# A change to a kernel

A Trainium2 kernel in raw Bass. Each change is traced through the code before it is run; then its result is given, and at the end why.

## The inputs

From the reference program:

~~~python
D_MODEL = 2048
BATCH = 1
SEQ = 512
DEPTH = 1
N_MIXERS = 4
N_SWA = (DEPTH + 3) // N_MIXERS
N_RWKV = (DEPTH + 2) // N_MIXERS
N_MLSTM = (DEPTH + 1) // N_MIXERS
N_FOX = DEPTH // N_MIXERS
SWA_HEAD_DIM = 64
SWA_HEADS = D_MODEL // SWA_HEAD_DIM
SWA_KV_HEADS = SWA_HEADS // 8
SWA_GROUP = SWA_HEADS // SWA_KV_HEADS
SWA_WIDTH = SWA_HEADS * SWA_HEAD_DIM
SWA_KV_WIDTH = SWA_KV_HEADS * SWA_HEAD_DIM
SWA_IN = 2 * SWA_WIDTH + 2 * SWA_KV_WIDTH
SWA_WINDOW = 128
SWA_BLOCK = 128
REL_BUCKETS = 32
REL_MAX_DIST = 128
RWKV_HEAD_DIM = 64
RWKV_HEADS = D_MODEL // RWKV_HEAD_DIM
RWKV_DECAY_LORA = 96
RWKV_AAA_LORA = 96
RWKV_N_MIX = 6
MLSTM_HEADS = 8
MLSTM_V_DIM = D_MODEL // MLSTM_HEADS
MLSTM_QK_DIM = MLSTM_V_DIM // 2
MLSTM_QK_WIDTH = MLSTM_HEADS * MLSTM_QK_DIM
MLSTM_V_WIDTH = MLSTM_HEADS * MLSTM_V_DIM
MLSTM_IN = 2 * MLSTM_QK_WIDTH + 3 * MLSTM_V_WIDTH + 2 * MLSTM_HEADS
MLSTM_CHUNK = 128
FOX_HEAD_DIM = 64
FOX_HEADS = D_MODEL // FOX_HEAD_DIM
FOX_BLOCK = 128
def setup_inputs(seed=0):
    out = dict(first_inputs(seed))
    for name, value in second_inputs(seed + 1).items():
        if name != "x":
            out[name + "_2"] = value
    return out
def setup_inputs(seed=0):
    import zlib
    import numpy as np
    out = dict(_drawn_inputs(seed))
    spreads = {}
    factors = {'swa_norm': 4.499,
     'swa_q_gain': 8.0,
     'swa_k_gain': 8.0,
     'swa_sinks': 8.0,
     'norm_w_2': 3.905,
     'q_norm_w_2': 8.0,
     'k_norm_w_2': 7.46,
     'lambda_q1_2': 4.056,
     'lambda_k1_2': 2.952,
     'subln_w_2': 8.0}
    for name, (base, spread) in spreads.items():
        noise = np.random.default_rng([zlib.crc32(name.encode()), seed]).standard_normal(out[name].shape)
        drawn = base * np.exp(spread * noise) if base else spread * noise
        out[name] = __import__('jax').numpy.asarray(drawn.astype(out[name].dtype))
    for name, factor in factors.items():
        out[name] = (out[name] * factor).astype(out[name].dtype)
    return out
~~~

## The kernel

This version passes the check below. Parts that the changes do not touch are left out, as marked.

~~~python
import math
from contextlib import ExitStack
import numpy as np
import concourse.bass as bass
from concourse import mybir
P = 128
TOK = 512
META = 16
ALL = META + TOK
D = 2048
KC = D // P
NB = TOK // P
QTR = KC // 4
POINTS = 8
HEADS, KV, HD = 32, 4, 64
SWA_K = HEADS * HD
SWA_V = SWA_K + KV * HD
SWA_GATE = SWA_V + KV * HD
UNITS = 4
BUCKETS, MAX_DIST = 32, 128
REL_COLS = 3 * P - 1
REL_PITCH = 4 * P
# ... lines 23 to 39 left out
def shape_constants():
# ... lines 41 to 46 left out
    before = (k < m).astype(f)
# ... lines 48 to 59 left out
    dist = 2 * P - 1 - np.arange(REL_COLS)
# ... lines 61 to 66 left out
    outside = np.broadcast_to(np.where(inside, 0, MASKED).astype(f), (HEADS, REL_COLS))
    return {"c_mats": mats, "c_rope": np.stack([cos, sin]), "c_causal": causal, "c_strict": strict,
            "c_rel": np.stack([onehot, np.ascontiguousarray(outside)])}
def build(nc, x, rel_bias, norm1, w_in1, q_gain1, k_gain1, sinks, w_out1, meta, norm2, w_in2, q_gain2, k_gain2,
          lq1, lk1, lq2, lk2, subln, w_out2, c_mats, c_rope, c_causal, c_strict, c_rel, rel_rows, x1, out):
    with ExitStack() as ctx:
        def sb(name, shape, dt=F32, scope=ctx):
            return scope.enter_context(nc.sbuf_tensor(name, shape, dt))
# ... lines 75 to 84 left out
        ident, head_ones, ones, before = (mats[:, i, :] for i in range(4))
# ... lines 86 to 103 left out
        relw = sb("relw", [BUCKETS, HEADS], scope=rel)
        relc = sb("relc", [BUCKETS, 2, REL_COLS], scope=rel)
        relb = sb("relb", [HEADS, REL_COLS], scope=rel)
        rel.close()
        p1 = sb("p1", [P, 4, 2 * P], scope=one)
        rel_end = sb("rel_end", [P, 160], scope=one)
        sink = sb("sink", [P, 2, HEADS], scope=one)
        sink_u = sb("sink_u", [P, 2, 2, 2], scope=one)
        bias = sb("bias", [P, 2, 2, 2 * P], scope=one)
        kh2 = sb("kh2", [P, KV, TOK], F32R, scope=one)
        kl2 = sb("kl2", [P, KV, TOK], F32R, scope=one)
        v2 = sb("v2", [P, KV, NB, 2, HD], scope=one)
# ... lines 116 to 161 left out
        S = ps("S", [P, 2, TOK])
# ... lines 163 to 176 left out
        rel_mm, rel_ok, rel_out = sem("rel_mm"), sem("rel_ok"), sem("rel_out")
# ... lines 178 to 184 left out
        a_ev = sem("a_ev")
# ... lines 186 to 207 left out
        b_z, b_abs, b_e, b_ln, b_sp, b_lk, b_c, b_a, b_pv, b_zero, b_sum, b_kh, b_kl, b_lh, b_ll, b_out = (
            sem("b_" + n) for n in ("z", "abs", "e", "ln", "sp", "lk", "c", "a", "pv", "zero", "sum", "kh", "kl", "lh", "ll",
                                    "out"))
        exact_ok = sem("exact_ok")
        def after(eng, s, value):
            if not isinstance(value, int) or value > 0:
# ... lines 214 to 219 left out
        x1_v = bass.AP(tensor=x1.tensor, offset=0, ap=[[TOK, P], [P * TOK, KC], [1, TOK]])
        out_v = out.rearrange("(t p) n -> p t n", p=P)
        ds = bass.ds
# ... lines 223 to 226 left out
        DF_PV = {9 + 4 * j: j for j in range(NB)}
        DF_EXP = {2 + 2 * n: n for n in range(2 * NB)}
        DF_W = {5 + 4 * j: j for j in range(NB)}
        DF_PT = {8 + 4 * j: j for j in range(NB)}
        SB_Z = {1 + 4 * n: n for n in range(NB + 1)}
        SB_LK = {2 + 4 * n: n for n in range(NB + 1)}
        SB_C = {5 + 4 * n: n for n in range(NB + 1)}
        SB_SPLIT = {3 + 4 * n: n for n in range(NB + 1)}
        SB_LATER = {7 + 4 * n: n for n in range(NB)}
        SB_A = {6 + 4 * n: n for n in range(NB + 1)}
        SB_PV = {8 + 4 * n: n for n in range(NB + 1)}
        SWA_S = {3: 0, 5: 1, 7: 2, 9: 3}
        SWA_T = {7: 0, 9: 1, 11: 2, 13: 3}
        SWA_PV = {8: 0, 10: 1, 12: 2, 14: 3}
        def sb_tile(n):
            if n < NB:
                t = NB - 1 - n
                return P, META + P * t, P * t
            return META, 0, 0
        block = ctx.enter_context(nc.Block())
        @block.sync
        def _(sp):
            def weights(tile, slot, w_v, col):
                for part, s in enumerate((raw_in[slot], raw_late[slot])):
                    c = slice(part * KC // 2, part * KC // 2 + KC // 2)
                    after(sp, w_lo, 4 * (tile - 2) + 2 * part + 2)
                    sp.dma_start(raw[:, slot, c, :], w_v[:, c, ds(col, P)]).then_inc(s, 16)
            sp.dma_start(mats[:, :, :], c_mats.rearrange("k p m -> p k m")).then_inc(mats_in, 16)
            def x_columns(t):
                sp.dma_start(rows[:, :, TOK * t:TOK * t + TOK], x_v[:, :, TOK * t:TOK * t + TOK]).then_inc(x_in[t], 16)
            def kv_weights(g):
                after(sp, w_lo, 4 * (g - 2) + 4)
                for half, col in enumerate((SWA_K, SWA_V)):
                    sp.dma_start(raw[:, g % 2, :, HD * half:HD * half + HD],
                                 w1_v[:, :, col + HD * g:col + HD * g + HD]).then_inc(raw_in[g % 2], 16)
            x_columns(0)
            kv_weights(0)
            for t in range(1, NB):
# ... lines 265 to 274 stand in the diff
                weights(T_UNIT + 2 * u + 1, 1, w1_v, SWA_GATE + P * (4 * g + i))
            for g in range(KV):
                unit_loads(0, g)
            for i in range(1, UNITS):
                for g in range(KV):
                    unit_loads(i, g)
            def out_loads(first, w_v, residual, store):
                def tile(i, half):
                    c = 2 * i + half
                    weights(first + c, half, w_v, P * c)
                    residual(c, i, half)
                for half in range(2):
                    tile(0, half)
                with sp.Fori(1, KC // 2) as i:
                    for half in range(2):
                        tile(i, half)
                        store(2 * i + half - 2, half)
            def x_tile(c, i, half):
                if isinstance(c, int) and c == 0:
                    sp.wait_ge(a_out, 8 * UNITS)
                after(sp, r_t, c - 1)
                sp.dma_start((chain_sq if half else chain_raw)[:, 0:TOK].rearrange("p (t n) -> p t n", t=NB),
                             x_v[:, :, ds(P * c, P)]).then_inc(r_in[half], 16)
            def x1_store(c, half):
                sp.wait_ge(x1_sum, c + 1)
                sp.dma_start(x1_v[:, ds(c, 1), :].rearrange("p a n -> p (a n)"),
                             mixed[:, ds(c, 1), :].rearrange("p a n -> p (a n)")).then_inc(x1_out, 16)
            def x1_tile(c, i, half):
                if isinstance(c, int) and c == 0:
                    sp.wait_ge(d_out, N2)
                    sp.wait_ge(b_out, N2)
                after(sp, y_raw, c - 1)
                sp.dma_start((chain_sq if half else chain_raw)[:, 0:TOK],
                             x1_v[:, ds(c, 1), :].rearrange("p a n -> p (a n)")).then_inc(y_in[half], 16)
            def out_store(c, half):
                sp.wait_ge(y_sum, c + 1)
                sp.dma_start(out_v[:, :, ds(P * c, P)],
                             (gate_raw if half else gate_e)[:, :].rearrange("p (t n) -> p t n", t=NB)).then_inc(y_out[half], 16)
            def head_load(h, ti):
                weights(T_HEAD + 8 * h + ti, ti % 2, w2_v, TILES2[ti][1] + P * h)
            out_loads(T_OUT1, wo1_v, x_tile, x1_store)
            head_load(0, 0)
            head_load(0, 1)
            for half in range(2):
                x1_store(KC - 2 + half, half)
            for ti in range(2, len(TILES2)):
                if ti != SBQ:
                    head_load(0, ti)
            with sp.Fori(1, N2) as h:
                for ti in range(len(TILES2)):
                    if ti != SBQ:
                        head_load(h, ti)
            sp.wait_ge(x1_out, 16 * KC)
            out_loads(T_OUT2, wo2_v, x1_tile, out_store)
            for half in range(2):
                out_store(KC - 2 + half, half)
            for half in range(2):
                sp.wait_ge(y_out[half], 16 * (KC // 2))
        @block.gpsimd
        def _(pool):
            for col, g in enumerate((q_gain1, k_gain1, q_gain2, k_gain2)):
                for half in range(2):
                    pool.dma_start(gains[HD * half:HD * half + HD, col:col + 1],
                                   g.rearrange("(p a) -> p a", a=1)).then_inc(c_in, 16)
            pool.dma_start(gains[:, 4:5], subln.rearrange("(p a) -> p a", a=1)).then_inc(c_in, 16)
            pool.dma_start(sink[:, 1, :], sinks.rearrange("(a n) -> a n", a=1).broadcast_to([P, HEADS])).then_inc(c_in, 16)
            pool.dma_start(relw[:, :], rel_bias).then_inc(c_in, 16)
            pool.dma_start(relc[:, :, :], c_rel.rearrange("k p m -> p k m")).then_inc(c_in, 16)
            def bias_rows(i, g):
                after(pool, a_neg, 8 * (4 * i + g - 1))
# ... lines 345 to 350 stand in the diff
            def sinks_of(i, g):
                u = 4 * i + g
                after(pool, a_es, 8 * (u - 1))
                pool.tensor_copy(sink_u[:, g % 2, :, :], sink[:, :, ds(8 * g + 2 * i, 2)]).then_inc(sinku_ok, 1)
            for g in range(KV):
                if g:
                    bias_rows(0, g)
                sinks_of(0, g)
            for i in range(1, UNITS):
                for g in range(KV):
                    bias_rows(i, g)
                    sinks_of(i, g)
            pool.wait_ge(a_out, 8 * UNITS)
            pool.dma_start(metar[:, :], meta).then_inc(m_in, 16)
            pool.dma_start(strict, c_strict.rearrange("k p m -> p k m")).then_inc(m_in, 16)
            for n, v in enumerate((lq1, lk1, lq2, lk2)):
                pool.dma_start(lamv[:, n, :], v.rearrange("(a n) -> a n", a=1).broadcast_to([P, HD])).then_inc(m_in, 16)
            pool.dma_start(rope[:, :, :], c_rope.rearrange("k p m -> p k m")).then_inc(c2_in, 16)
            pool.dma_start(causal[:, :], c_causal).then_inc(c2_in, 16)
            def sb_query_weights(h):
                after(pool, w_lo, 4 * (T_HEAD + 8 * h + SBQ - 2) + 4)
                pool.dma_start(raw[:, 0, :, :], w2_v[:, :, ds(P * h, P)]).then_inc(sbq_in, 16)
            sb_query_weights(0)
            with pool.Fori(1, N2) as h:
                sb_query_weights(h)
        @block.tensor
        def _(pe):
            def product(dst, slot, k, cols, last, chunk_done):
                for n, (w, v) in enumerate(((wh, xh), (wh, xl), (wl, xh))):
                    for d, (a, b) in zip(dst, cols):
                        mm = pe.matmul(d, w[:, slot, k, :], v[:, k, a:b], start=(k == 0 and n == 0),
                                       stop=(k == KC - 1 and n == 2))
                if last:
                    mm.then_inc(tile_done, 1)
                elif chunk_done:
                    mm.then_inc(chunk_done, 1)
            def gemm(tile, slot, dst, cols, at_point, chunk_ready=None, chunk_done=None):
                for k in range(KC):
# ... lines 389 to 396 left out
            SPLIT = [(0, ALL // 2), (ALL // 2, ALL)]
            def x_bank(c):
                return S[:, c % 2, :] if c % 4 < 2 else G[:, c % 4, :]
            def x_transpose_in(c):
                if c % 4 == 0:
                    pe.wait_ge(x_in[c // 4], 16)
                if c >= 4:
                    pe.wait_ge(x_lo, c - 3)
                for t in range(NB):
                    mm = pe.transpose(x_bank(c)[:, P * t:P * t + P], rows[:, t, P * c:P * c + P], ident)
                mm.then_inc(t_done, 1)
            def next_chunk(k):
                pe.wait_ge(x_lo, k + 1)
                if k + 4 < KC:
                    x_transpose_in(k + 4)
            pe.wait_ge(mats_in, 16)
            pe.wait_ge(gain_in, 16 * 2)
            pe.transpose(T[:, 0:2 * KC], gain_rows, ident[0:2 * KC, 0:2 * KC]).then_inc(gain_t, 1)
            for c in range(4):
                x_transpose_in(c)
            def first_factors():
                pe.wait_ge(diag_ok, NB)
                for t in range(NB):
                    mm = pe.matmul(O[:, P * t:P * t + P], ones, diag[:, t, :], start=True, stop=True)
                mm.then_inc(rs1_mm, 1)
                pe.wait_ge(c_in, 16 * 12)
                pe.wait_ge(gain_ok, 1)
                pe.matmul(T[0:HEADS, 0:REL_COLS], relw[:, :], relc[:, 0, :], start=True, stop=True).then_inc(rel_mm, 1)
            def kv_stat_of(g):
                pe.wait_ge(kv_raw, g + 1)
                pe.matmul(G[:, g, :], head_ones, chain_sq[:, 0:TOK], start=True, stop=True).then_inc(kv_stat, 1)
            def kv_transpose(g):
                if g:
                    pe.wait_ge(kv_v, g)
                else:
                    pe.wait_ge(rel_ok, 1)
                for t in range(NB):
                    mm = pe.transpose(T[:, P * t:P * t + P], chain_raw[:, P * t:P * t + P], ident)
# ... lines 435 to 445 stand in the diff
                gemm(T_KV + g, g % 2, [G[:, g, :]], PLAIN, at_point, next_chunk if g == 0 else None)
            def swa_stat(u):
                after(pe, q_sq, u + 1)
                after(pe, a_pT, 4 * u)
                for j in range(NB):
                    mm = pe.matmul(G[:, 2, 2 * j:2 * j + 2], chain_sq[:, P * j:P * j + P], head_ones[:, 0:P:HD],
                                   start=True, stop=True)
                mm.then_inc(q_stat, 1)
            def swa_scores(u, g, j):
                a, width = (0, P) if j == 0 else (P * (j - 1), 2 * P)
                if j == 0:
                    after(pe, q_lo, 2 * u + 2)
                    pe.wait_ge(kv_lo, 2 * KV)
                after(pe, a_ev, 4 * u + j - 1)
                for hh in range(2):
                    q_block = qs[:, hh, P * j:P * j + P]
                    dst = S[:, j % 2, 2 * P * hh:2 * P * hh + width]
                    pe.matmul(dst, q_block, kh2[:, g, a:a + width], start=True, stop=False)
                    mm = pe.matmul(dst, q_block, kl2[:, g, a:a + width], start=False, stop=True)
                mm.then_inc(a_s, 1)
            def swa_transpose(u, j):
                after(pe, a_p, 8 * u + 2 * j + 2)
                after(pe, a_pT, 4 * u + j - 1)
                dst = G[:, 2, :] if j % 2 else T[:, :]
                for s in range(1 if j == 0 else 2):
                    for hh in range(2):
                        b = 2 * s + hh
                        mm = pe.transpose(dst[:, P * b:P * b + P], p1[:, 2 * (j % 2) + hh, P * s:P * s + P], ident)
                mm.then_inc(a_t, 1)
            def swa_values(u, g, j):
                after(pe, a_pT, 4 * u + j + 1)
                if j == 0:
                    pe.wait_ge(kv_v, KV)
                    after(pe, a_out, 2 * u - 1)
                elif j == 2:
                    after(pe, a_out, 2 * u)
                dst = (G[:, 3, :] if j >= 2 else O[:, :])[:, 2 * P * (j % 2):2 * P * (j % 2) + 2 * P]
                blocks = [0] if j == 0 else [j - 1, j]
                for s, b in enumerate(blocks):
                    mm = pe.matmul(dst, v2[:, g, b, :, :].rearrange("p a n -> p (a n)"),
                                   pT1[:, j % 2, 2 * P * s:2 * P * s + 2 * P], start=(s == 0),
                                   stop=(s == len(blocks) - 1))
                mm.then_inc(a_pv, 1)
            def swa_step(u, g, m):
                if m == 2:
                    swa_stat(u)
                if m in SWA_T:
                    swa_transpose(u, SWA_T[m])
                if m in SWA_S:
                    swa_scores(u, g, SWA_S[m])
                if m in SWA_PV:
                    swa_values(u, g, SWA_PV[m])
            def swa_window(i, g, attend):
                u, gp = 4 * i + g, window(i, g)[1]
# ... lines 500 to 507 stand in the diff
                after(pe, q_sq, u)
                gemm(T_UNIT + 2 * u, 0, [G[:, 0, :]], PLAIN, query_step)
                if isinstance(u, int) and u == 0:
                    pe.wait_ge(kv_ln, 2)
                after(pe, g_ev, u)
                gemm(T_UNIT + 2 * u + 1, 1, [G[:, 1, :]], PLAIN, lambda p: swa_step(u, g, p))
            for g in range(KV):
                swa_window(0, g, attend=g > 0)
            for i in range(1, UNITS):
                for g in range(KV):
                    swa_window(i, g, attend=True)
            for m in range(8, 16):
                swa_step(4 * UNITS - 1, 3, m)
            def x_transpose(c, half):
                after(pe, r_in[half], 8 * (c - half) + 16)
                after(pe, r_col, c)
                src = chain_sq if half else chain_raw
                for t in range(NB):
                    mm = pe.transpose(T[:, P * t:P * t + P], src[:, P * t:P * t + P], ident)
                mm.then_inc(r_t, 1)
            def meta_transpose():
                pe.wait_ge(meta_rows, 1)
                pe.wait_ge(a_out, 8 * UNITS)
                for c in range(KC):
                    mm = pe.transpose(O[:, META * c:META * c + META], metar[:, P * c:P * c + P], ident[0:META, 0:META])
                mm.then_inc(meta_t, 1)
            def out1_tile(i, half, last=False):
                c = 2 * i + half
                first = isinstance(c, int) and c == 0
                if first:
                    pe.wait_ge(q_lo, 2 * 4 * UNITS)
                    pe.wait_ge(q_sq, 4 * UNITS)
                    pe.wait_ge(g_ev, 4 * UNITS)
                    pe.wait_ge(a_pT, 4 * 4 * UNITS)
                after(pe, x1_sum, c - 1)
                def at_point(p):
                    if p == 4:
                        x_transpose(c, half)
                    if p == 6 and isinstance(c, int) and c == 2:
# ... lines 547 to 564 left out
            def out2_tile(i, half):
                c = 2 * i + half
                first = isinstance(c, int) and c == 0
# ... lines 568 to 696 left out
            def head(h, attend):
                for ti, (name, _, two, with_meta) in enumerate(TILES2):
                    for owner, back in OWNERS2[name]:
                        if owner in ("dfq", "dfk"):
                            after(pe, n_ln, 2 * (h - back) + (1 if owner == "dfq" else 2))
                        elif owner in ("dfg", "sbg"):
# ... lines 703 to 705 left out
                    def at_point(p, ti=ti):
                        if isinstance(h, int) and h == 0 and ti == 0 and p == 6:
# ... lines 708 to 714 left out
                        elif attend:
                            sb_step(h - 1, 8 * ti + p)
                    first = isinstance(h, int) and h == 0 and ti == 0
                    if first:
                        pe.wait_ge(x1_sum, KC - 1)
                    if with_meta and isinstance(h, int) and h == 0 and ti == 1:
# ... lines 721 to 731 left out
        def _(act):
            A = nc.scalar.activation
            KV_LOADS = 2 * 16 * (KV // 2)
# ... lines 735 to 737 left out
            def kv_loaded(g):
                return (raw_in[g % 2], 32 * (g // 2 + 1), "whole") if g < KV else unit_loaded(0, 0)
# ... lines 740 to 763 left out
                act.wait_ge(t_done, c + 1)
                A(xh[:, c, META:ALL], x_bank(c), ACT.Copy, scale=gnorm[:, 0, c:c + 1]).then_inc(x_hi, 1)
            for n, norm in enumerate((norm1, norm2)):
                act.dma_start(gain_rows[KC * n:KC * n + KC, :], norm.rearrange("(c p) -> c p", p=P)).then_inc(gain_in, 16)
            nc.scalar.preload_act_table_set("natural_log_exp_and_others")
            act.wait_ge(sets_ok, 1)
            act.wait_ge(gain_ok, 1)
            for c in range(4):
                x_hi_of(c)
            for quarter in range(4):
                split(0, 0, quarter, kv_loaded(0))
                for c in range(4 + 3 * quarter, 7 + 3 * quarter):
                    x_hi_of(c)
            for quarter in range(4):
                split(0, 1, quarter, kv_loaded(1))
                if quarter < 2:
                    if quarter:
                        act.wait_ge(sq_act, quarter)
                    row_sum(quarter)
            act.wait_ge(sq_act, 2)
            act.wait_ge(sq_dve, 2)
            A(rstd[:, 0, 0:NB], ssq[:, 0, 0:NB], ACT.Ln, bias=eps[:, 0:1], scale=1.0 / D).then_inc(rs_done, 1)
            act.wait_ge(rs_done, 1)
            A(rstd[:, 0, 0:NB], rstd[:, 0, 0:NB], ACT.Exp, scale=-0.5).then_inc(rs_done, 1)
            act.wait_ge(rs1_mm, 1)
            A(rs1[:, :], O[:, :], ACT.Copy).then_inc(rs1_ok, 1)
            def kv_chain(g):
                act.wait_ge(kv_ev, g + 1)
                after(act, kv_t, g)
                A(chain_sq[:, 0:TOK], chain_raw[:, 0:TOK], ACT.Square).then_inc(kv_raw, 1)
            def kv_rstd(g):
                act.wait_ge(kv_stat, g + 1)
                A(chain_rs[:, 0:TOK], G[:, g, :], ACT.Ln, bias=eps[:, 0:1], scale=1.0 / HD).then_inc(kv_ln, 1)
                act.wait_ge(kv_ln, g + 1)
                A(chain_rs[:, 0:TOK], chain_rs[:, 0:TOK], ACT.Exp, scale=-0.5).then_inc(kv_rs, 1)
            def kv_split(g):
                act.wait_ge(kv_n, g + 1)
                for half in range(2):
# ... lines 802 to 815 stand in the diff
                if isinstance(u, int) and u == 0:
                    act.wait_ge(rs1_mm, 1)
                act.wait_ge(kv_stat, KV)
                after(act, q_stat, u)
                A(chain_sq[:, 0:TOK], G[:, 0, :], ACT.Square).then_inc(q_sq, 1)
                for hh in range(2):
                    A(qs[HD * hh:HD * hh + HD, hh, :], G[HD * hh:HD * hh + HD, 0, :], ACT.Copy).then_inc(q_hi, 1)
            def q_rstd(u):
                after(act, q_var, u + 1)
                A(rq[:, 1, :], rq[:, 0, :], ACT.Ln).then_inc(q_ln, 1)
                after(act, q_ln, u + 1)
                after(act, a_ev, 4 * u)
                A(rq[:, 1, :], rq[:, 1, :], ACT.Exp, scale=-0.5).then_inc(q_rs, 1)
            def swa_evict(u, j):
# ... lines 830 to 835 stand in the diff
                    mm = A(p1[:, 2 * (j % 2) + hh, 0:width], S[:, j % 2, 2 * P * hh:2 * P * hh + width], ACT.Copy,
                           scale=rq[:, 1, n:n + 1])
                mm.then_inc(a_ev, 1)
            def swa_exp(u, g, j):
                width = P if j == 0 else 2 * P
                for hh in range(2):
                    n = 2 * j + hh
                    p = p1[:, 2 * (j % 2) + hh, 0:width]
                    after(act, a_neg, 8 * u + n + 1)
                    A(p, p, ACT.Exp, bias=st1[:, n, 0:1], scale=-1.0, accum_out=st1[:, n, 1:2]).then_inc(a_exp, 1)
                    after(act, sinku_ok, u + 1)
                    A(st1[:, n, 2:3], sink_u[:, g % 2, 1, hh:hh + 1], ACT.Exp, bias=st1[:, n, 0:1]).then_inc(a_es, 1)
            def swa_pT(u, j):
                width = 2 * P if j == 0 else 4 * P
                after(act, a_t, 4 * u + j + 1)
                after(act, a_pv, 4 * u + j - 1)
                A(pT1[:, j % 2, 0:width], (G[:, 2, :] if j % 2 else T[:, :])[:, 0:width], ACT.Copy).then_inc(a_pT, 1)
            def gate_exp(u):
                after(act, g_ev, u + 1)
                after(act, g_ok, u)
                A(gate_e[:, :], gate_in[:, :], ACT.Exp, scale=-1.0).then_inc(g_act, 1)
                after(act, g_act, 3 * u + 1)
                A(gate_e[:, :], gate_e[:, :], ACT.Ln, bias=1.0).then_inc(g_act, 1)
            def gate_sigmoid(u):
                after(act, g_act, 3 * u + 2)
                A(gate_e[:, :], gate_e[:, :], ACT.Exp, scale=-1.0).then_inc(g_act, 1)
            def swa_step(u, g, m):
                if m == 0:
# ... lines 864 to 875 stand in the diff
                    gate_sigmoid(u)
            def swa_window(i, g, attend):
                u = 4 * i + g
# ... lines 879 to 889 stand in the diff
                for m in range(8):
                    swa_step(u, g, m)
                    if m % 2 == 0:
                        split(T_UNIT // 2 + u + 1, 0, m // 2, unit_loaded(u + 1, 0))
            for g in range(KV):
                swa_window(0, g, attend=g > 0)
            for i in range(1, UNITS):
                for g in range(KV):
                    swa_window(i, g, attend=True)
            for m in range(8, 16):
                swa_step(4 * UNITS - 1, 3, m)
            def mixed_hi():
                for c in range(KC):
                    A(xh[:, c, META:ALL], mixed[:, c, :], ACT.Copy).then_inc(split_hi, 1)
            def x_column(c, half):
                after(act, r_t, c + 1)
                after(act, x1_sum, c - 1)
                A((gate_e if half else chain_rs)[:, 0:TOK], T[:, :], ACT.Copy).then_inc(r_col, 1)
            def x1_square(c, half):
                after(act, x1_sum, c + 1)
                after(act, sq_sum, c - 1)
                A((y_col if half else gate_raw)[:, :], mixed[:, ds(c, 1), :].rearrange("p a n -> p (a n)"),
                  ACT.Square).then_inc(sq_col, 1)
            def x1_hi(c):
                act.wait_ge(chunk_free, c + 1) if c < KC - 1 else act.wait_ge(tile_done, T_OUT1 + KC)
                act.wait_ge(x1_sum, c + 1)
                A(xh[:, c, META:ALL], mixed[:, c, :], ACT.Copy, scale=gnorm[:, 1, c:c + 1]).then_inc(x_hi, 1)
            def out1_tile(i, half):
                c = 2 * i + half
                if not (isinstance(c, int) and c == 0):
                    x1_square(c - 1, 1 - half)
                for quarter in range(4):
                    split(T_OUT1 // 2 + i + half, 1 - half, quarter, out_loaded(OUT1_LOADS, i + half, 1 - half))
                x_column(c, half)
            def meta_sums():
                act.wait_ge(m_in, 16 * 6)
                junk = S[0:META, :, :].rearrange("p a b -> p (a b)")
                for half in range(2):
# ... lines 928 to 1082 left out
            def head(h, attend):
                for ti in range(len(TILES2)):
                    for p in range(POINTS):
# ... lines 1086 to 1089 left out
                        elif attend:
# ... lines 1091 to 1093 left out
                        if isinstance(h, int) and h == 0 and ti == 0 and p == 7:
# ... lines 1095 to 1108 left out
            def out2_tile(i, half, last=False):
# ... lines 1110 to 1114 left out
                elif not (isinstance(i, int) and i == 0):
# ... lines 1116 to 1129 left out
        def _(dve):
# ... lines 1131 to 1156 left out
                    x_lo_of(c)
            for quarter in range(4):
                split(0, 1, quarter)
                if quarter < 2:
                    if quarter:
                        dve.wait_ge(sq_dve, quarter)
                    row_sum(2 + quarter)
            dve.wait_ge(rs_done, 2)
            for t in range(NB):
                V.tensor_scalar(diag[:, t, :], ident, rstd[:, 0, t:t + 1], None, ALU.mult).then_inc(diag_ok, 1)
            V.tensor_scalar(row_eps[:, :], ssq[:, 0, 0:NB], EPS / D, EPS * EPS, ALU.mult, ALU.add)
            dve.wait_ge(c_in, 16 * 12)
            V.tensor_tensor(gains[:, 1:2], gains[:, 1:2], gains[:, 0:1], ALU.mult)
            V.tensor_scalar(gains[:, 2:3], gains[:, 2:3], HD ** -0.5, None, ALU.mult)
            V.tensor_scalar(gains[:, 4:5], gains[:, 4:5], 1.0 - LAM_INIT, None, ALU.mult)
            V.tensor_scalar(sink[:, 0, :], sink[:, 1, :], -1.0, None, ALU.mult).then_inc(sink_ok, 1)
            dve.wait_ge(rel_mm, 1)
            V.scalar_tensor_tensor(out=relb[:, :], in0=T[0:HEADS, 0:REL_COLS], scalar=HD ** 0.5, in1=relc[:, 1, :],
                                   op0=ALU.mult, op1=ALU.add).then_inc(rel_ok, 1)
            def kv_evict(g):
                dve.wait_ge(tile_done, g + 1)
                dve.wait_ge(rs1_ok, 1)
                after(dve, kv_t, g)
                after(dve, kv_n, g)
                V.tensor_tensor(chain_raw[:, 0:TOK], G[:, g, :], rs1[:, :], ALU.mult).then_inc(kv_ev, 1)
            def kv_finish(g):
                dve.wait_ge(kv_rs, g + 1)
                if g:
                    dve.wait_ge(kv_lo, 2 * g)
                V.scalar_tensor_tensor(out=qn[0:HD, :], in0=chain_raw[0:HD, 0:TOK], scalar=gains[0:HD, 1:2],
                                       in1=chain_rs[0:HD, 0:TOK], op0=ALU.mult, op1=ALU.mult).then_inc(kv_n, 1)
                dve.wait_ge(kv_t, g + 1)
                V.tensor_copy(v2[:, g, :, :, :], T[:, :].rearrange("p (t a n) -> p t a n", t=NB, a=2)[:, :, 1:2, :]
                              .broadcast_to([P, NB, 2, HD])).then_inc(kv_v, 1)
            def kv_split(g):
                for half in range(2):
                    dve.wait_ge(kv_hi, 2 * g + 1 + half)
                    V.tensor_tensor(kl2[HD * half:HD * half + HD, g, :], qn[0:HD, :], kh2[0:HD, g, :].bitcast(F32),
# ... lines 1195 to 1205 stand in the diff
            def swa_bias(i, u, g, j):
                width = P if j == 0 else 2 * P
                if j == 0:
                    after(dve, bias_in[g % 2], 16 * (2 * i + g // 2 + 1))
                    after(dve, sinku_ok, u + 1)
                after(dve, a_ev, 4 * u + j + 1)
                for hh in range(2):
                    n = 2 * j + hh
                    p = p1[:, 2 * (j % 2) + hh, 0:width]
                    V.tensor_tensor_reduce(p, p, bias[:, g % 2, hh, 2 * P - width:2 * P], -HD ** -0.5,
                                           sink_u[:, g % 2, 0, hh:hh + 1], ALU.add, ALU.min,
                                           st1[:, n, 0:1]).then_inc(a_neg, 1)
            def swa_scale(u, j):
                width = P if j == 0 else 2 * P
                for hh in range(2):
                    n = 2 * j + hh
                    p = p1[:, 2 * (j % 2) + hh, 0:width]
                    after(dve, a_es, 8 * u + n + 1)
                    V.tensor_tensor(st1[:, n, 3:4], st1[:, n, 1:2], st1[:, n, 2:3], ALU.add).then_inc(a_mid, 1)
                    after(dve, a_mid, 16 * u + 2 * n + 1)
                    V.reciprocal(st1[:, n, 4:5], st1[:, n, 3:4]).then_inc(a_mid, 1)
                    after(dve, a_mid, 16 * u + 2 * n + 2)
                    V.tensor_scalar(p, p, st1[:, n, 4:5], None, ALU.mult).then_inc(a_p, 1)
            def swa_out(i, u, g, half):
                after(dve, g_ok, u + 1)
                after(dve, a_pv, 4 * u + 2 * half + 2)
                src = (G[:, 3, :] if half else O[:, :]).rearrange("p (b a n) -> p b a n", b=2, a=2)
                for hh in range(2):
                    lo, hi = HD * hh, HD * hh + HD
                    of = lambda t: t.rearrange("p (b n) -> p b n", b=2)
                    mm = V.tensor_tensor(
                        of(mixed[lo:hi, ds(4 * g + i, 1), 2 * P * half:2 * P * half + 2 * P]
                           .rearrange("p a n -> p (a n)")),
                        src[lo:hi, :, hh:hh + 1, :].rearrange("p b a n -> p b (a n)"),
                        of(sg1[lo:hi, 2 * P * half:2 * P * half + 2 * P]), ALU.mult)
                mm.then_inc(a_out, 1)
            def gate_finish(u):
                after(dve, g_act, 3 * u + 3)
                after(dve, a_out, 2 * u)
                V.tensor_tensor(sg1[:, :], gate_in[:, :], gate_e[:, :], ALU.mult).then_inc(g_ok, 1)
            def gate_evict(u):
                after(dve, tile_done, T_UNIT + 2 * u + 2)
                after(dve, g_ok, u)
                V.tensor_tensor(gate_in[:, :], G[:, 1, :], rs1[:, :], ALU.mult).then_inc(g_ev, 1)
            def swa_step(i, u, g, m):
                if m == 0:
                    for hh in range(2):
                        lo, hi = HD * hh, HD * hh + HD
                        after(dve, q_hi, 2 * u + 1 + hh)
                        V.tensor_tensor(qs[HD - lo:P - lo, hh, :], G[lo:hi, 0, :], qs[lo:hi, hh, :].bitcast(F32),
                                        ALU.subtract).then_inc(q_lo, 1)
                if m == 2:
                    after(dve, q_stat, u + 1)
                    after(dve, q_ln, u)
                    of = lambda t: t.rearrange("p (j h) -> p j h", j=NB)
                    V.scalar_tensor_tensor(out=of(rq[:, 0, :]), in0=of(G[:, 2, 0:2 * NB]), scalar=1.0 / HD,
                                           in1=row_eps[:, :].rearrange("p (j a) -> p j a", a=1).broadcast_to([P, NB, 2]),
                                           op0=ALU.mult, op1=ALU.add).then_inc(q_var, 1)
                if m - 3 in SWA_S:
                    swa_scale(u, SWA_S[m - 3])
                if m - 1 in SWA_S:
                    swa_bias(i, u, g, SWA_S[m - 1])
                if m == 8:
                    gate_evict(u)
                if m == 12:
                    gate_finish(u)
                if m in (13, 15):
                    swa_out(i, u, g, m // 14)
            def swa_window(i, g, attend):
                u = 4 * i + g
                ip, gp = window(i, g)
# ... lines 1277 to 1287 stand in the diff
                for m in range(8):
                    swa_step(i, u, g, m)
                    if m % 2 == 0:
                        split(T_UNIT // 2 + u + 1, 0, m // 2)
            for g in range(KV):
                swa_window(0, g, attend=g > 0)
            for i in range(1, UNITS):
                for g in range(KV):
                    swa_window(i, g, attend=True)
            for m in range(8, 16):
                swa_step(UNITS - 1, 4 * UNITS - 1, 3, m)
            def mixed_lo(base):
                for c in range(KC):
                    dve.wait_ge(split_hi, base + c + 1)
                    V.tensor_tensor(xl[:, c, META:ALL], mixed[:, c, :], xh[:, c, META:ALL].bitcast(F32),
                                    ALU.subtract).then_inc(split_lo, 1)
            def x1_add(c, half):
                after(dve, tile_done, T_OUT1 + c + 1)
                after(dve, r_col, c + 1)
                if isinstance(c, int) and c == 0:
                    dve.wait_ge(split_lo, KC)
                V.tensor_tensor(mixed[:, ds(c, 1), :].rearrange("p a n -> p (a n)"), G[:, half, :],
                                (gate_e if half else chain_rs)[:, 0:TOK], ALU.add).then_inc(x1_sum, 1)
            def x1_squares(c, half):
                after(dve, sq_col, c + 1)
                sq = (y_col if half else gate_raw)[:, :]
                if isinstance(c, int) and c == 0:
                    V.tensor_copy(x1_sq[:, :], sq).then_inc(sq_sum, 1)
                else:
                    dve.wait_ge(sq_sum, c)
                    V.tensor_tensor(x1_sq[:, :], x1_sq[:, :], sq, ALU.add).then_inc(sq_sum, 1)
            def x1_lo(c):
                dve.wait_ge(x_hi, KC + c + 1)
                V.scalar_tensor_tensor(out=xl[:, c, META:ALL], in0=mixed[:, c, :], scalar=gnorm[:, 1, c:c + 1],
                                       in1=xh[:, c, META:ALL].bitcast(F32), op0=ALU.mult,
                                       op1=ALU.subtract).then_inc(x_lo, 1)
            def out1_tile(i, half):
                c = 2 * i + half
                for quarter in range(4):
                    split(T_OUT1 // 2 + i + half, 1 - half, quarter)
                if not (isinstance(c, int) and c == 0):
# ... lines 1329 to 1344 left out
            def meta_columns():
                dve.wait_ge(meta_t, 1)
                meta_cols = later[:, 0:META * KC].rearrange("p (c m) -> p c m", c=KC)
                V.tensor_tensor(meta_cols, O[:, 0:META * KC].rearrange("p (c m) -> p c m", c=KC),
                                gnorm[:, 1, :].rearrange("p (c a) -> p c a", a=1).broadcast_to([P, KC, META]),
# ... lines 1350 to 1516 left out
            def head(h, attend):
                for ti in range(len(TILES2)):
                    for p in range(POINTS):
# ... lines 1520 to 1523 left out
                        elif attend:
# ... lines 1525 to 1527 left out
                    if isinstance(h, int) and h == 0 and ti == 0:
# ... lines 1529 to 1560 left out
def kernel(**inputs):
# ... lines 1562 to 1573 left out
    args.append(nc.dram_tensor("rel_rows", (HEADS * P + 1, REL_PITCH), F32, kind="Internal").ap())
# ... lines 1575 to 1579 left out
~~~

## The check

Each version is built for the chip and then run in the instruction-level simulator with its race detector on. The run must end, and the outputs must be finite and agree with the reference within bounds. A version can fail by a data race, a semaphore race, a deadlock, NaN or inf, wrong values, a read of memory that it has not written, or a refusal by the build. The simulator fills memory that was never written with NaN and refuses most reads of bytes that still belong to an earlier tile. The race detector takes semaphore waits and drains, with what follows from them, as order. Queue order serves between TensorE's matmuls and transposes, except in the row-tile case below; on another engine it does not order a compute instruction's write after an earlier compute instruction's read, whatever the distance. It also counts as data races, when nothing orders them, two engines on one PSUM bank and 32-partition quadrant, reads included; two matmuls from different row tiles of one tiling mode into one bank and quadrant; and two Pool instructions in which different Q7 cores both read or both write the same 16 partitions, the cores being counted from each operand's start partition. A wait on an engine's compute instruction covers its earlier compute instructions. Most reads of SBUF or PSUM bytes last written under another tensor's name are refused, padding included.

## Change 1, to the kernel above

~~~diff
--- before.py
+++ after.py
@@ -265,10 +265,6 @@
                 x_columns(t)
             for g in range(1, KV):
                 kv_weights(g)
-            sp.wait_ge(rel_ok, 1)
-            sp.dma_start(bass.AP(tensor=rel_rows.tensor, offset=0,
-                                 ap=[[P * REL_PITCH, HEADS], [REL_PITCH + 1, P], [1, REL_COLS]]),
-                         relb[:, :].rearrange("h (a n) -> h a n", a=1).broadcast_to([HEADS, P, REL_COLS])).then_inc(rel_out, 16)
             def unit_loads(i, g):
                 u = 4 * i + g
                 weights(T_UNIT + 2 * u, 0, w1_v, P * (4 * g + i))
@@ -345,6 +341,10 @@
                 pool.dma_start(bias[:, g % 2, :, :],
                                rel_rows[ds((8 * g + 2 * i) * P, 2 * P), P - 1:3 * P - 1]
                                .rearrange("(h p) c -> p h c", p=P)).then_inc(bias_in[g % 2], 16)
+            pool.wait_ge(rel_ok, 1)
+            pool.dma_start(bass.AP(tensor=rel_rows.tensor, offset=0,
+                                   ap=[[P * REL_PITCH, HEADS], [REL_PITCH + 1, P], [1, REL_COLS]]),
+                           relb[:, :].rearrange("h (a n) -> h a n", a=1).broadcast_to([HEADS, P, REL_COLS])).then_inc(rel_out, 16)
             pool.wait_ge(rel_out, 16)
             bias_rows(0, 0)
             pool.wait_ge(sink_ok, 1)
@@ -435,11 +435,11 @@
                 mm.then_inc(kv_t, 1)
             for g in range(KV):
                 def at_point(p, g=g):
-                    if g == 1 and p == 1:
+                    if g == 1 and p == 3:
                         first_factors()
-                    if g and p == 3:
+                    if g and p == 5:
                         kv_stat_of(g - 1)
-                    if g and p == 4:
+                    if g and p == 6:
                         kv_transpose(g - 1)
                 if g == 1:
                     pe.wait_ge(x_lo, KC)
@@ -500,8 +500,8 @@
                 def query_step(p):
                     if attend:
                         swa_step(u - 1, gp, 8 + p)
-                    elif p in (3, 4):
-                        (kv_stat_of if p == 3 else kv_transpose)(KV - 1)
+                    elif p in (5, 6):
+                        (kv_stat_of if p == 5 else kv_transpose)(KV - 1)
                 if isinstance(u, int) and u < 2:
                     pe.wait_ge(kv_ln, u + 1)
                 after(pe, q_lo, 2 * u)
@@ -802,14 +802,14 @@
                     A(kh2[HD * half:HD * half + HD, g, :], qn[0:HD, :], ACT.Copy).then_inc(kv_hi, 1)
             for g in range(1, KV):
                 for m in range(POINTS):
-                    if m == 1:
+                    if m == 4:
                         kv_chain(g - 1)
-                    if m == 4:
+                    if m == 6:
                         kv_rstd(g - 1)
-                    if m == 6:
-                        kv_split(g - 1)
                     if m % 2 == 0:
                         split((g + 1) // 2, (g + 1) % 2, m // 2, kv_loaded(g + 1))
+                    if m == 7:
+                        kv_split(g - 1)
             def q_split(u):
                 after(act, tile_done, T_UNIT + 2 * u + 1)
                 after(act, a_s, 4 * u)
@@ -830,6 +830,8 @@
                 width = P if j == 0 else 2 * P
                 after(act, a_s, 4 * u + j + 1)
                 after(act, q_rs, u + 1)
+                if isinstance(u, int) and u == 0:
+                    act.wait_ge(rel_out, 16)
                 after(act, a_t, 4 * u + j - 1)
                 for hh in range(2):
                     n = 2 * j + hh
@@ -864,12 +866,12 @@
                     q_split(u)
                 if m == 2:
                     q_rstd(u)
+                if m in SWA_T:
+                    swa_pT(u, SWA_T[m])
                 if m in SWA_S:
                     swa_evict(u, SWA_S[m])
                 if m - 2 in SWA_S:
                     swa_exp(u, g, SWA_S[m - 2])
-                if m in SWA_T:
-                    swa_pT(u, SWA_T[m])
                 if m == 9:
                     gate_exp(u)
                 if m == 11:
@@ -879,11 +881,11 @@
                 for m in range(8):
                     if attend:
                         swa_step(u - 1, window(i, g)[1], 8 + m)
-                    elif m == 1:
+                    elif m == 4:
                         kv_chain(KV - 1)
-                    elif m == 4:
+                    elif m == 6:
                         kv_rstd(KV - 1)
-                    elif m == 6:
+                    elif m == 7:
                         kv_split(KV - 1)
                     if m % 2 == 0:
                         split(T_UNIT // 2 + u, 1, m // 2, unit_loaded(u, 1))
@@ -1195,11 +1197,10 @@
                                     ALU.subtract).then_inc(kv_lo, 1)
             for g in range(1, KV):
                 for m in range(POINTS):
-                    if m == 0:
+                    if m == 3:
                         kv_evict(g - 1)
-                    if m == 5:
+                    if m == 7:
                         kv_finish(g - 1)
-                    if m == 7:
                         kv_split(g - 1)
                     if m % 2 == 0:
                         split((g + 1) // 2, (g + 1) % 2, m // 2)
@@ -1277,11 +1278,10 @@
                 for m in range(8):
                     if attend:
                         swa_step(ip, u - 1, gp, 8 + m)
-                    elif m == 0:
+                    elif m == 3:
                         kv_evict(KV - 1)
-                    elif m == 5:
+                    elif m == 7:
                         kv_finish(KV - 1)
-                    elif m == 7:
                         kv_split(KV - 1)
                     if m % 2 == 0:
                         split(T_UNIT // 2 + u, 1, m // 2)
~~~

### Trace

**Step 1. Hunks in order.**
- sync: the `rel_ok` wait and the `relb` → `rel_rows` DMA (`rel_out`, +16) are removed.
- gpsimd: the same wait and DMA are added before `pool.wait_ge(rel_out, 16)`.
- PE kv gemms: `first_factors` moves from p 1 to 3, `kv_stat_of` from 3 to 5, and `kv_transpose` from 4 to 6 (banks T, O, G[:, g-1]).
- PE window 0: the KV-1 stat and transpose move from 3, 4 to 5, 6.
- ACT kv loop: `kv_chain` moves from m 1 to 4, `kv_rstd` from 4 to 6, and `kv_split` from 6 to 7, after the split.
- `swa_evict`: for int u == 0 a `rel_out` wait is added.
- ACT `swa_step`: `swa_pT` now precedes evict and exp (p1, pT1, T, G[:,2]).
- ACT window 0: the same moves to 4, 6, 7.
- DVE kv loop: `kv_evict` moves from 0 to 3, `kv_finish` from 5 to 7, with `kv_split` still at 7.
- DVE window 0: the same.

**Step 2. What left with the sync block.** The wait on `rel_ok` and its DMA went. The loads behind it are `weights(T_UNIT...)`, each with `after(sp, w_lo, 4 * (tile - 2) + 2 * part + 2)`. For tile 4, if T_UNIT is 4 (its line is left out), this is 10, so two quarters of tile 2 are split and its 64 on `raw_in[0]` has been waited for. Slot reuse and the `raw_in` counts never needed `rel_ok`.

**Step 3. Is the DMA legal on Pool?** There is no cast, no transpose and no PSUM. The source is relb, 32 partitions by a zero-step 128 by 383. The destination has steps 65536, 513 and 1. Rows of 383 are shorter than 513, and 127*513+383 = 65534 is below 65536, so no element is named twice. It makes 32*128 = 4096 runs. Both slowest dims are 32, so k is 16 and each engine gets 256 plus completion. A 16-byte descriptor and 16 KiB per ring partition leave room: 257*16 is about 4 KiB. The Trainium skill's page on debugging hangs names an overfull Pool carveout as a cause; this count is below it.

**Step 4. Can Pool block the others?** Before `rel_ok` Pool has issued all 12 `c_in` DMAs (8+1+1+1+1). PE `first_factors` waits `c_in` 192, DVE waits the same, then `rel_mm`, then gives `rel_ok`. None needs a later Pool instruction. `sinku_ok` is first needed at DVE's `swa_bias`, much later. `bias_rows(0,0)` stays behind `rel_out`, so its DRAM read is ordered.

**Step 5. Who overwrites relb?** The closed `rel` scope holds 128 + 3064 + 1532 = 4724 bytes. p1 takes 4096 and `rel_end` 640, together 4736, so `sink` starts beyond, even if pieces are padded to 32 bytes (128+3072+1536 = 4736). The question is p1's first write. It is `swa_evict(0, 0)` at m = 3, and over `relb`'s own bytes `swa_evict(0, 1)` at m = 5 (`p1[:, 3, :]`), both called with int u = 0, now after `act.wait_ge(rel_out, 16)`. Relw and relc were read before `rel_ok`, which Pool waited for. DVE and PE touch p1 only after `a_ev`/`a_p`. The full count of 16 means all source bytes were consumed. No printed line writes `rel_end`.

**Step 6. kv round g = 1 by hand.** PE runs tile 1, already split.
- ACT pre-loop waits `rs1_mm`: PE p = 3 gives it from `diag_ok`, which follows `rs_done` 2. ACT then gives `rs1_ok`.
- DVE splits quarters 0 and 1 of tile 2 (ACT does them at m 0, 2). At m 3 `kv_evict(0)` needs `tile_done` 1 and `rs1_ok`.
- ACT m 4 `kv_chain(0)` needs `kv_ev` 1, then quarter 2 is split.
- PE p 5 needs `kv_raw` 1. ACT m 6 needs `kv_stat` 1, then splits quarter 3.
- PE p 6 needs `rel_ok`, then gives `kv_t` 1.
- DVE m 6 takes quarter 3, which ACT gives before its own m 7. DVE m 7 needs `kv_rs` 1 and gives `kv_n` 1. It then needs `kv_t` 1 and gives `kv_v` 1.
- ACT m 7 needs `kv_n` 1 and gives `kv_hi` 2, which DVE `kv_split` takes.

No edge points backward. The split's own slot wait is left out; tile 0 is finished by then.

**Step 7. Round g = 2 for hazards.** `kv_evict(1)` rewrites chain_raw after `kv_t` 1 (PE) and `kv_n` 1 (DVE's own read). ACT's Square is covered by the earlier `kv_rs` 1. `kv_chain(1)` rewrites chain_sq after `kv_t` 1, behind PE's stat read. `kv_rstd(1)` rewrites chain_rs, read by `kv_finish(0)`; ACT waited `kv_n` 1 in `kv_split(0)` at m 7 of the previous round. `kv_transpose(1)` writes T after `kv_v` 1. qn is rewritten after `kv_lo` 2, and ACT's reads are behind `kv_hi` 2. `kv_stat` writes G[:, 1] after `kv_raw` 2, itself after `kv_ev` 2.

**Step 8. Last trip, window 0.** `kv_evict(3)` at m 3 needs `tile_done` 4. PE p 5 needs `kv_raw` 4, p 6 needs `kv_v` 3. DVE m 7 needs `kv_t` 4, ACT m 7 needs `kv_n` 4. Tile 5's gemm starts after `kv_ln` 2. Its p = 3 scores need `kv_lo` 8, which DVE gives from m 7 without tile 5. `swa_stat` writes G[:, 2] after `q_sq`, which ACT issues after all `kv_rstd`. ACT's q_split overwrites chain_sq after `kv_stat` 4.

**Step 9. Does pT first deadlock?** At m = 7, `pT(0)` needs `a_t` 4u+1. PE transpose(0) precedes its scores(2) and needs `a_p` 8u+2, from DVE m 6, from exp(0) at ACT m 5. At m = 9, `pT(1)` needs transpose(1), needing `a_p` 8u+4 from DVE m 8, from exp(1) at ACT m 7. At m = 11, `pT(2)` needs `a_p` 8u+6 from DVE m 10, fed by exp(2) at m 9. At m = 13 exp(3), from m 11, feeds it. DVE's bias(2) and bias(3) need evictions of ACT m 7 and 9, both available. PE values(0) at m 8 gets `a_pT` from m 7.

**Step 10. Coverage lost from `a_pT`.** It used to imply evict(j+2) and exp(j+1). Does a reader rely on that? Scores into S wait `a_ev` 4u+j-1, naming evict(j-2). Evict(j) waits `a_t` 4u+j-1 before overwriting p1. pT(j) waits `a_pv` 4u+j-1, freeing its pT1 half. `swa_bias` waits `a_ev` of its own block. The last pT at m 13 still follows evict(3) and exp(3), so the phase-end wait `a_pT` 64 covers the same.

**Step 11. Forecast.** The riskiest access is p1's first write over relb while the Pool queue's DMA may be reading it; `act.wait_ge(rel_out, 16)` closes it. The moved chains keep every data wait and form no cycle. Hidden split waits are the residual doubt. The version is expected to pass.

Verdict before the run: it passes the check (chance of passing: 88 in 100).

### Result

The version passed the check. It also gave the right result on a Trainium2 chip.

## Why change 1 passed

A near version failed with a data race:

~~~text
RaceCondition: Single-core race (core 0)
WRITE(p1) without proper synchronization with prior op READ(relb) that updates rel_out to 16, but this WRITE only waited on rel_out >= 0. The prior op is SDMA packets on SWDGE queue 0 (qPoolDynamic) engines 0,1,2,3,4,5,6,7,8,9,10,11,12,13,14,15 (#12 on engine 0).
Prior Instruction I-585 :  PL DMACopy wait:S[rel_ok]>=1 out=[dt.float32@rel_rows_set:[[65536, 32], [513, 128], [1, 383]]] in=[dt.float32@relb_set:[[383, 32], [0, 128], [1, 383]]] queue=qPoolDynamic mode=Copy oob_is_err=True cce_op=AluOpType.bypass single_packet=False ant_dge_precooked=False  update:S[rel_out]+=16
[cut]
~~~

From that version to this one:

~~~diff
--- before.py
+++ after.py
@@ -831,4 +831,6 @@
                 after(act, a_s, 4 * u + j + 1)
                 after(act, q_rs, u + 1)
+                if isinstance(u, int) and u == 0:
+                    act.wait_ge(rel_out, 16)
                 after(act, a_t, 4 * u + j - 1)
                 for hh in range(2):
~~~

The weak place is the memory shared by `relb` and `p1`. `rel.close()` frees `relw`, `relc` and `relb` (4724 bytes) and `p1` takes 4096 bytes of that space, so the broadcast DMA reads `relb` where ACT later writes `p1`. The first such write is `swa_evict` for u = 0, whose other waits (`a_s`, `q_rs`) concern PE and ACT work, not the DMA.

The new `act.wait_ge(rel_out, 16)` closes it: the full 16 means that every engine's share has landed, so `relb` has been read. The near version differs only by that wait. Its message names the pair: WRITE(p1) against READ(relb) by I-585 on qPoolDynamic, with "only waited on rel_out >= 0". Pool's own `rel_out` wait comes before `bias_rows(0, 0)`, too late to help ACT, which first meets Pool's `sinku_ok` in `swa_exp`, after the second eviction, the one that writes `p1[:, 3, :]` over `relb`.

In the earlier passing kernel the DMA ran on sync's queue, ahead of the unit weight loads. ACT waits for those loads through `unit_loaded`, whose increments on the same SDMA engines land after earlier writes. That this is what covered the read is likely, not shown by a run. The deciding rule, that a compute engine may write over a DMA's source only after a wait or a drain that covers its completion, comes from the message and from the check's terms; that the full count shows completion is on the Trainium skill's page on DMA.

The trace in hindsight. Step 5 decided it: it placed `p1` over `relb`, looked for the evictions of u = 0 and found them closed by the `rel_out` wait. The recounted sums hold: 4724 and 4736 bytes, 65534 below 65536, 192 on `c_in`, and 257 descriptors per engine. Step 2 rested on an assumed `T_UNIT` of 4, and step 6 on the left-out head of `split`. The pass settles both doubts for this build, along with the order of `swa_pT` before the eviction and the Pool ring's room.

To carry over. When a DMA whose source shares bytes with a later tensor moves to another queue, find the first writer of those bytes and check that a wait or a drain, or what follows from them, orders it after that DMA's full completion, since a wait on the old queue's later transfers does not by itself cover it.
